# Gated linear attention, second head pair: mix-gate, SiLU and operand-split work regrouped by token half, with the hand-off to the output projection

A Trainium2 kernel in raw Bass, reviewed for correctness before it was run.

## The reference

~~~python
import jax, jax.numpy as jnp
from jax import lax
import numpy as np
D_MODEL = 1024
BATCH = 1
SEQ = 1024
DEPTH = 1
CHUNK = 64
Q_BLOCK = 128
SB_HEADS = 8
SB_HEAD_DIM = D_MODEL // SB_HEADS
SB_WIDTH = SB_HEADS * SB_HEAD_DIM
RET_HEADS = 4
RET_KEY_DIM = D_MODEL // RET_HEADS
RET_VAL_DIM = D_MODEL // RET_HEADS
RET_QK_WIDTH = RET_HEADS * RET_KEY_DIM
RET_WIDTH = RET_HEADS * RET_VAL_DIM
ROPE_BASE = 10000.0
EPS = 1e-6
SPLIT_SIZES = (SB_WIDTH, SB_WIDTH, SB_WIDTH, SB_WIDTH,
               RET_QK_WIDTH, RET_QK_WIDTH, RET_WIDTH, RET_WIDTH,
               D_MODEL, D_MODEL)
IN_COLS = sum(SPLIT_SIZES)
SPLIT_POINTS = tuple(int(v) for v in np.cumsum(SPLIT_SIZES)[:-1])
def rms_norm(x, gain):
    xf = x.astype(jnp.float32)
    y = xf * lax.rsqrt(jnp.mean(xf * xf, axis=-1, keepdims=True) + EPS)
    return (y * gain.astype(jnp.float32)).astype(x.dtype)
def split_heads(t, n_heads):
    b, s, w = t.shape
    return t.reshape(b, s, n_heads, w // n_heads).transpose(0, 2, 1, 3)
def merge_heads(t):
    b, h, s, d = t.shape
    return t.transpose(0, 2, 1, 3).reshape(b, s, h * d)
def rotary(t):
    s, d = t.shape[2], t.shape[3]
    inv_freq = ROPE_BASE ** (-jnp.arange(0, d, 2, dtype=jnp.float32) / d)
    ang = jnp.arange(s, dtype=jnp.float32)[:, None] * inv_freq[None, :]
    cos, sin = jnp.cos(ang), jnp.sin(ang)
    tf = t.astype(jnp.float32)
    t1, t2 = tf[..., : d // 2], tf[..., d // 2:]
    out = jnp.concatenate([t1 * cos - t2 * sin, t1 * sin + t2 * cos], axis=-1)
    return out.astype(t.dtype)
def stick_breaking_attention(q, k, v):
    b, h, s, d = q.shape
    nb = s // Q_BLOCK
    qb = q.reshape(b, h, nb, Q_BLOCK, d).transpose(2, 0, 1, 3, 4)
    kpos = jnp.arange(s)
    scale = d ** -0.5
    def block(args):
        qi, i = args
        z = jnp.einsum('bhqd,bhkd->bhqk', qi, k).astype(jnp.float32) * scale
        qpos = i * Q_BLOCK + jnp.arange(Q_BLOCK)
        mask = kpos[None, :] < qpos[:, None]
        log_keep = jnp.where(mask, jax.nn.log_sigmoid(-z), 0.0)
        suffix = lax.cumsum(log_keep, axis=3, reverse=True) - log_keep
        w = jnp.where(mask, jnp.exp(jax.nn.log_sigmoid(z) + suffix), 0.0)
        return jnp.einsum('bhqk,bhkd->bhqd', w.astype(v.dtype), v)
    out = lax.map(block, (qb, jnp.arange(nb)))
    return out.transpose(1, 2, 0, 3, 4).reshape(b, h, s, d)
def chunkwise_retention(q, k, v):
    dtype = v.dtype
    q, k, v = (a.astype(jnp.float32) for a in (q, k, v))
    b, h, s, dk = q.shape
    dv = v.shape[-1]
    n = s // CHUNK
    log_gamma = jnp.log1p(-jnp.exp2(-5.0 - jnp.arange(h, dtype=jnp.float32)))
    qc = q.reshape(b, h, n, CHUNK, dk)
    kc = k.reshape(b, h, n, CHUNK, dk)
    vc = v.reshape(b, h, n, CHUNK, dv)
    idx = jnp.arange(CHUNK, dtype=jnp.float32)
    intra_decay = jnp.exp(log_gamma[:, None, None] * jnp.abs(idx[:, None] - idx[None, :]))
    scores = jnp.einsum('bhnqd,bhnkd->bhnqk', qc, kc) * intra_decay[None, :, None]
    intra = jnp.einsum('bhnqk,bhnke->bhnqe', scores, vc)
    q_decay = jnp.exp(log_gamma[:, None] * (idx + 1.0))[None, :, :, None]
    k_decay = jnp.exp(log_gamma[:, None] * (CHUNK - 1.0 - idx))[None, :, :, None]
    chunk_decay = jnp.exp(log_gamma * CHUNK)[None, :, None, None]
    def step(state, inp):
        qi, ki, vi = inp
        out = jnp.einsum('bhqd,bhde->bhqe', qi * q_decay, state)
        state = state * chunk_decay + jnp.einsum('bhkd,bhke->bhde', ki * k_decay, vi)
        return state, out
    init = jnp.zeros((b, h, dk, dv), jnp.float32)
    xs = (qc.transpose(2, 0, 1, 3, 4), kc.transpose(2, 0, 1, 3, 4), vc.transpose(2, 0, 1, 3, 4))
    _, inter = lax.scan(step, init, xs)
    out = intra + inter.transpose(1, 2, 0, 3, 4)
    return out.reshape(b, h, s, dv).astype(dtype)
def first_inputs(seed: int = 0) -> dict:
    key = jax.random.key(seed)
    ks = jax.random.split(key, 10)
    f32 = jnp.float32
    x = jax.random.normal(ks[0], (BATCH, SEQ, D_MODEL), f32)
    norm_gain = 1.0 + 0.05 * jax.random.normal(ks[1], (DEPTH, D_MODEL), f32)
    w_in = jax.random.normal(ks[2], (DEPTH, D_MODEL, IN_COLS), f32) * D_MODEL ** -0.5
    b_merge = 0.01 * jax.random.normal(ks[3], (DEPTH, 2, D_MODEL), f32)
    sb_q_gain = 1.0 + 0.05 * jax.random.normal(ks[4], (DEPTH, SB_HEAD_DIM), f32)
    sb_k_gain = 1.0 + 0.05 * jax.random.normal(ks[5], (DEPTH, SB_HEAD_DIM), f32)
    ret_out_gain = 1.0 + 0.05 * jax.random.normal(ks[6], (DEPTH, RET_HEADS, RET_VAL_DIM), f32)
    w_branch_sb = jax.random.normal(ks[7], (DEPTH, SB_WIDTH, D_MODEL), f32) * SB_WIDTH ** -0.5
    w_branch_ret = jax.random.normal(ks[8], (DEPTH, RET_WIDTH, D_MODEL), f32) * RET_WIDTH ** -0.5
    w_out = jax.random.normal(ks[9], (DEPTH, D_MODEL, D_MODEL), f32) * D_MODEL ** -0.5
    return {"x": x, "norm_gain": norm_gain, "w_in": w_in, "b_merge": b_merge,
            "sb_q_gain": sb_q_gain, "sb_k_gain": sb_k_gain, "ret_out_gain": ret_out_gain,
            "w_branch_sb": w_branch_sb, "w_branch_ret": w_branch_ret, "w_out": w_out}
def first_block(x, norm_gain, w_in, b_merge, sb_q_gain, sb_k_gain, ret_out_gain,
              w_branch_sb, w_branch_ret, w_out):
    for layer in range(DEPTH):
        h = rms_norm(x, norm_gain[layer])
        proj = jnp.einsum('bsd,dc->bsc', h, w_in[layer])
        (sb_q, sb_k, sb_v, sb_g, r_q, r_k, r_v, r_g, m_sb, m_ret) = jnp.split(proj, SPLIT_POINTS, axis=-1)
        qa = rms_norm(split_heads(sb_q, SB_HEADS), sb_q_gain[layer])
        ka = rms_norm(split_heads(sb_k, SB_HEADS), sb_k_gain[layer])
        va = split_heads(sb_v, SB_HEADS)
        out_a = merge_heads(stick_breaking_attention(qa, ka, va)) * jax.nn.silu(sb_g)
        qb = rotary(split_heads(r_q, RET_HEADS))
        kb = rotary(split_heads(r_k, RET_HEADS)) * (RET_KEY_DIM ** -0.5)
        vb = split_heads(r_v, RET_HEADS)
        ret = chunkwise_retention(qb, kb, vb)
        ret = rms_norm(ret, ret_out_gain[layer][None, :, None, :])
        out_b = merge_heads(ret) * jax.nn.silu(r_g)
        p_a = jnp.einsum('bsw,wd->bsd', out_a, w_branch_sb[layer])
        p_b = jnp.einsum('bsw,wd->bsd', out_b, w_branch_ret[layer])
        merged = (jax.nn.sigmoid(m_sb + b_merge[layer, 0]) * p_a
                  + jax.nn.sigmoid(m_ret + b_merge[layer, 1]) * p_b)
        x = x + jnp.einsum('bsd,de->bse', merged, w_out[layer])
    return x
N_META = 16
D_MIX = D_MODEL
GLA_HEADS = 4
GLA_DK = D_MIX // 4 // GLA_HEADS
GLA_DV = D_MIX // 2 // GLA_HEADS
GLA_RANK = 16
GLA_TAU = 16.0
GLA_CHUNK = 64
GLA_PAD = GLA_CHUNK - N_META
SWA_HEADS = 8
SWA_KV_HEADS = 2
SWA_GROUP = SWA_HEADS // SWA_KV_HEADS
SWA_HD = D_MIX // 2 // SWA_HEADS
SWA_WINDOW = 128
SWA_BLOCK = 128
ROPE_DIM = SWA_HD // 4
ROPE_THETA = 500000.0
D_FF = 4 * D_MODEL
EPS_2 = 1e-5
IN_SIZES = (GLA_HEADS * GLA_DK,
            GLA_HEADS * GLA_DK,
            GLA_HEADS * GLA_DV,
            GLA_HEADS * GLA_DV,
            GLA_RANK,
            SWA_HEADS * SWA_HD,
            SWA_KV_HEADS * SWA_HD,
            SWA_KV_HEADS * SWA_HD)
D_IN = sum(IN_SIZES)
def rmsnorm(x, w):
    xf = x.astype(jnp.float32)
    y = xf * lax.rsqrt(jnp.mean(jnp.square(xf), axis=-1, keepdims=True) + EPS_2)
    return (y * w.astype(jnp.float32)).astype(x.dtype)
def partial_rope(x, pos):
    inv_freq = 1.0 / (ROPE_THETA ** (jnp.arange(0, ROPE_DIM, 2, dtype=jnp.float32) / ROPE_DIM))
    ang = pos.astype(jnp.float32)[:, None] * inv_freq[None, :]
    ang = jnp.concatenate([ang, ang], axis=-1)[:, None, :]
    cos, sin = jnp.cos(ang), jnp.sin(ang)
    xr = x[..., :ROPE_DIM].astype(jnp.float32)
    half = ROPE_DIM // 2
    rot = jnp.concatenate([-xr[..., half:], xr[..., :half]], axis=-1)
    xr = (xr * cos + rot * sin).astype(x.dtype)
    return jnp.concatenate([xr, x[..., ROPE_DIM:]], axis=-1)
def gla_chunk_step(S, inp):
    q, k, v, g = inp
    b = jnp.cumsum(g, axis=2)
    causal = jnp.tril(jnp.ones((GLA_CHUNK, GLA_CHUNK), dtype=bool))
    diff = b[:, :, :, None, :] - b[:, :, None, :, :]
    decay = jnp.exp(jnp.where(causal[None, None, :, :, None], diff, -jnp.inf))
    A = jnp.einsum('bhid,bhjd,bhijd->bhij', q, k, decay)
    o = (jnp.einsum('bhij,bhjv->bhiv', A, v)
         + jnp.einsum('bhid,bhdv->bhiv', q * jnp.exp(b), S))
    b_last = b[:, :, -1:, :]
    S = (jnp.exp(b_last[:, :, 0, :])[..., None] * S
         + jnp.einsum('bhjd,bhjv->bhdv', k * jnp.exp(b_last - b), v))
    return S, o
def gla_mixer(q, k, v, r, lr, w_gate_up, b_gate, gla_norm_w):
    B, L, _ = q.shape
    dtype = q.dtype
    g = jax.nn.log_sigmoid((lr @ w_gate_up + b_gate).astype(jnp.float32)) / GLA_TAU
    q = q.astype(jnp.float32).reshape(B, L, GLA_HEADS, GLA_DK) * (GLA_DK ** -0.5)
    k = k.astype(jnp.float32).reshape(B, L, GLA_HEADS, GLA_DK)
    v = v.astype(jnp.float32).reshape(B, L, GLA_HEADS, GLA_DV)
    g = g.reshape(B, L, GLA_HEADS, GLA_DK)
    pad = ((0, 0), (GLA_PAD, 0), (0, 0), (0, 0))
    Lp = L + GLA_PAD
    n_chunks = Lp // GLA_CHUNK
    def to_chunks(t):
        t = jnp.pad(t, pad).reshape(B, n_chunks, GLA_CHUNK, GLA_HEADS, t.shape[-1])
        return t.transpose(1, 0, 3, 2, 4)
    S0 = jnp.zeros((B, GLA_HEADS, GLA_DK, GLA_DV), jnp.float32)
    _, o = lax.scan(gla_chunk_step, S0, (to_chunks(q), to_chunks(k), to_chunks(v), to_chunks(g)))
    o = o.transpose(1, 0, 3, 2, 4).reshape(B, Lp, GLA_HEADS, GLA_DV)[:, GLA_PAD:]
    o = rmsnorm(o.astype(dtype), gla_norm_w)
    o = o * jax.nn.silu(r.reshape(B, L, GLA_HEADS, GLA_DV))
    return o.reshape(B, L, GLA_HEADS * GLA_DV)
def sink_softmax(scores, sink):
    sink_b = jnp.broadcast_to(sink, scores.shape[:-1] + (1,))
    p = jax.nn.softmax(jnp.concatenate([scores, sink_b], axis=-1), axis=-1)
    return p[..., :-1]
def swa_mixer(q, k, v, sinks, pos):
    B, L, _ = q.shape
    dtype = q.dtype
    q = partial_rope(q.reshape(B, L, SWA_HEADS, SWA_HD), pos) * (SWA_HD ** -0.5)
    k = partial_rope(k.reshape(B, L, SWA_KV_HEADS, SWA_HD), pos)
    v = v.reshape(B, L, SWA_KV_HEADS, SWA_HD)
    q = q.reshape(B, L, SWA_KV_HEADS, SWA_GROUP, SWA_HD)
    qm, qr = q[:, :N_META], q[:, N_META:]
    km, kr = k[:, :N_META], k[:, N_META:]
    vm, vr = v[:, :N_META], v[:, N_META:]
    sink = sinks.astype(jnp.float32).reshape(SWA_KV_HEADS, SWA_GROUP)
    sm = jnp.einsum('bqkgd,bjkd->bkgqj', qm, km).astype(jnp.float32)
    mmask = jnp.tril(jnp.ones((N_META, N_META), dtype=bool))
    pm = sink_softmax(jnp.where(mmask, sm, -jnp.inf), sink[None, :, :, None, None])
    om = jnp.einsum('bkgqj,bjkd->bqkgd', pm.astype(dtype), vm).reshape(B, N_META, SWA_HEADS * SWA_HD)
    S = L - N_META
    nb = S // SWA_BLOCK
    qb = qr.reshape(B, nb, SWA_BLOCK, SWA_KV_HEADS, SWA_GROUP, SWA_HD)
    def band(t):
        cur = t.reshape(B, nb, SWA_BLOCK, SWA_KV_HEADS, SWA_HD)
        prev = jnp.pad(t, ((0, 0), (SWA_BLOCK, 0), (0, 0), (0, 0)))[:, :S]
        prev = prev.reshape(B, nb, SWA_BLOCK, SWA_KV_HEADS, SWA_HD)
        return jnp.concatenate([prev, cur], axis=2)
    kw, vw = band(kr), band(vr)
    s_meta = jnp.einsum('bnqkgd,bjkd->bnkgqj', qb, km).astype(jnp.float32)
    s_win = jnp.einsum('bnqkgd,bnjkd->bnkgqj', qb, kw).astype(jnp.float32)
    rr = jnp.arange(SWA_BLOCK)[:, None]
    jj = jnp.arange(2 * SWA_BLOCK)[None, :]
    dist = SWA_BLOCK + rr - jj
    in_band = (dist >= 0) & (dist < SWA_WINDOW)
    blk = jnp.arange(nb)[:, None, None]
    wmask = in_band[None] & ((blk > 0) | (jj[None] >= SWA_BLOCK))
    s_win = jnp.where(wmask[None, :, None, None], s_win, -jnp.inf)
    p = sink_softmax(jnp.concatenate([s_meta, s_win], axis=-1),
                     sink[None, None, :, :, None, None]).astype(dtype)
    orr = (jnp.einsum('bnkgqj,bjkd->bnqkgd', p[..., :N_META], vm)
           + jnp.einsum('bnkgqj,bnjkd->bnqkgd', p[..., N_META:], vw))
    orr = orr.reshape(B, S, SWA_HEADS * SWA_HD)
    return jnp.concatenate([om, orr], axis=1)
def hybrid_layer(h, pos, norm_mix_w, w_in, w_gate_up, b_gate, gla_norm_w, sinks,
                 w_out, norm_ff_w, w_ff1, w_ff2):
    u = rmsnorm(h, norm_mix_w)
    proj = u @ w_in
    split_points = np.cumsum(IN_SIZES)[:-1].tolist()
    gq, gk, gv, gr, glr, sq, sk, sv = jnp.split(proj, split_points, axis=-1)
    o_gla = gla_mixer(gq, gk, gv, gr, glr, w_gate_up, b_gate, gla_norm_w)
    o_swa = swa_mixer(sq, sk, sv, sinks, pos)
    h = h + jnp.concatenate([o_gla, o_swa], axis=-1) @ w_out
    f = rmsnorm(h, norm_ff_w)
    return h + jnp.square(jax.nn.relu(f @ w_ff1)) @ w_ff2
def second_inputs(seed: int = 0) -> dict:
    key = jax.random.key(seed)
    ks = jax.random.split(key, 14)
    f32 = jnp.float32
    nrm = lambda k, shape, s: jax.random.normal(k, shape, f32) * s
    return {
        "x": nrm(ks[0], (BATCH, SEQ, D_MODEL), 1.0),
        "meta_tokens": nrm(ks[1], (N_META, D_MODEL), 1.0),
        "norm_mix_w": 1.0 + nrm(ks[2], (DEPTH, D_MODEL), 0.02),
        "w_in": nrm(ks[3], (DEPTH, D_MODEL, D_IN), D_MODEL ** -0.5),
        "w_gate_up": nrm(ks[4], (DEPTH, GLA_RANK, GLA_HEADS * GLA_DK), GLA_RANK ** -0.5),
        "b_gate": nrm(ks[5], (DEPTH, GLA_HEADS * GLA_DK), 0.1),
        "gla_norm_w": 1.0 + nrm(ks[6], (DEPTH, GLA_DV), 0.02),
        "sinks": nrm(ks[7], (DEPTH, SWA_HEADS), 1.0),
        "w_out": nrm(ks[8], (DEPTH, D_MIX, D_MODEL), D_MIX ** -0.5),
        "norm_ff_w": 1.0 + nrm(ks[9], (DEPTH, D_MODEL), 0.02),
        "w_ff1": nrm(ks[10], (DEPTH, D_MODEL, D_FF), D_MODEL ** -0.5),
        "w_ff2": nrm(ks[11], (DEPTH, D_FF, D_MODEL), D_FF ** -0.5),
        "final_norm_w": 1.0 + nrm(ks[12], (D_MODEL,), 0.02),
    }
def second_block(x, meta_tokens, norm_mix_w, w_in, w_gate_up, b_gate, gla_norm_w, sinks,
              w_out, norm_ff_w, w_ff1, w_ff2, final_norm_w):
    B = x.shape[0]
    meta = jnp.broadcast_to(meta_tokens[None].astype(x.dtype), (B, N_META, D_MODEL))
    h = jnp.concatenate([meta, x], axis=1)
    pos = jnp.arange(h.shape[1], dtype=jnp.int32)
    for layer in range(DEPTH):
        h = hybrid_layer(h, pos, norm_mix_w[layer], w_in[layer], w_gate_up[layer], b_gate[layer],
                         gla_norm_w[layer], sinks[layer], w_out[layer], norm_ff_w[layer],
                         w_ff1[layer], w_ff2[layer])
    return rmsnorm(h, final_norm_w)[:, N_META:]
def setup_inputs(seed=0):
    out = dict(first_inputs(seed))
    for name, value in second_inputs(seed + 1).items():
        if name != "x":
            out[name + "_2"] = value
    return out
def reference(
    x, norm_gain, w_in, b_merge, sb_q_gain, sb_k_gain, ret_out_gain, w_branch_sb, w_branch_ret,
    w_out, meta_tokens_2, norm_mix_w_2, w_in_2, w_gate_up_2, b_gate_2, gla_norm_w_2, sinks_2,
    w_out_2, norm_ff_w_2, w_ff1_2, w_ff2_2, final_norm_w_2,
):
    x = first_block(
        x, norm_gain, w_in, b_merge, sb_q_gain, sb_k_gain, ret_out_gain, w_branch_sb,
        w_branch_ret, w_out,
    )
    return second_block(
        x, meta_tokens_2, norm_mix_w_2, w_in_2, w_gate_up_2, b_gate_2, gla_norm_w_2, sinks_2,
        w_out_2, norm_ff_w_2, w_ff1_2, w_ff2_2, final_norm_w_2,
    )
_drawn_inputs = setup_inputs
def setup_inputs(seed=0):
    import zlib
    import numpy as np
    out = dict(_drawn_inputs(seed))
    spreads = {}
    factors = {'b_merge': 8.0,
     'sb_q_gain': 8.0,
     'sb_k_gain': 8.0,
     'ret_out_gain': 2.82,
     'norm_mix_w_2': 3.441,
     'b_gate_2': 3.183,
     'gla_norm_w_2': 6.839,
     'sinks_2': 64.0,
     'norm_ff_w_2': 10.416,
     'final_norm_w_2': 8.049}
    for name, (base, spread) in spreads.items():
        noise = np.random.default_rng([zlib.crc32(name.encode()), seed]).standard_normal(out[name].shape)
        drawn = base * np.exp(spread * noise) if base else spread * noise
        out[name] = __import__('jax').numpy.asarray(drawn.astype(out[name].dtype))
    for name, factor in factors.items():
        out[name] = (out[name] * factor).astype(out[name].dtype)
    return out
~~~

## The kernel before

This version passed the check below.

Parts that the change does not touch are left out, as marked.

~~~python
import numpy as np
import concourse.bass as bass
from concourse import mybir
from contextlib import ExitStack
SEQ, DM = 1024, 1024
P = 128
KT = DM // P
TT = SEQ // P
HALF = 512
BC = 256
META = 16
NT = SEQ + META
SB_HEADS, RET_HEADS = 8, 4
GLA_LEVELS = (64, 32, 16, 8, 4, 2, 1, 0)
KEYS = 2 * P + META
NEG = -1.0e30
LOG_EXP = "natural_log_exp_and_others"
CLAMP = 40.0
def shape_tables():
    f = np.float32
    t = np.arange(SEQ, dtype=f)
    inv = (f(10000.0) ** (-np.arange(0, 256, 2, dtype=f) / f(256))).astype(f)
# ... lines 23 to 55 left out
def build(nc, x, norm_gain, w_in, b_merge, sb_q_gain, sb_k_gain, ret_out_gain, w_branch_sb, w_branch_ret, w_out,
# ... lines 57 to 59 left out
    ACT, ALU, AX = mybir.ActivationFunctionType, mybir.AluOpType, mybir.AxisListType
# ... lines 61 to 74 left out
    NB = [at(f"nb{j}", [P, HALF]) for j in range(4)]
# ... lines 76 to 83 left out
    OUT = at("out_t", [P, KT, SEQ])
# ... lines 85 to 94 left out
    XT = [work(f"xt{u}", [P, DM]) for u in range(4)]
    XS = [work(f"xs{u}", [P, DM]) for u in range(4)]
# ... lines 97 to 99 left out
    Q = work("q", [P, 2, SEQ])
    K = work("k", [P, 2, SEQ])
    V = work("v", [P, TT, BC])
    L = [work(f"l{u}", [P, SEQ]) for u in range(2)]
    R = [work(f"r{u}", [P, SEQ]) for u in range(2)]
    C = [work(f"c{u}", [P, SEQ]) for u in range(2)]
    WT = [work(f"wt{u}", [P, TT, 2 * P]) for u in range(2)]
# ... lines 107 to 112 left out
    RQ = work("rq", [P, 2, SEQ])
    RK = work("rk", [P, 2, SEQ])
    RV = work("rv", [P, TT, BC])
# ... lines 116 to 118 left out
    AT = [work(f"at{u}", [P, SEQ]) for u in range(2)]
    RT = [work(f"rt{u}", [P, HALF]) for u in range(4)]
    pos[0] = work_at + 64 * 1024
    XB = [work(f"xb{u}", [P, 2, BC]) for u in range(2)]
    pos[0] = work_at
    SQ = work("sq", [P, 4, SEQ])
    SK = work("sk", [P, 2, NT])
    SV = work("sv", [P, TT, 2, 192])
    SVM = work("svm", [META, 2, 192])
# ... lines 128 to 134 left out
    SS = [work(f"ss{u}", [P, 4, KEYS]) for u in range(3)]
    SKR = at("skr", [P, NT], off=sbuf_at)
    PR = [work(f"pr{u}", [P, HALF]) for u in range(2)]
    SM = work("sm", [P, 3, 4, 4])
    KMT = work("kmt", [META, P])
    KMR = work("kmr", [P, META])
    PT = [[at(f"pt{u}{c}", [P, HALF], off=out_at + (3 * u + c) * HALF * 4) for c in range(3)] for u in range(2)]
    pos[0] = work_at
    GQ = work("gq", [P, 2, SEQ])
    GK = work("gk", [P, 2, NT])
    GB = work("gb", [P, 2, NT])
    GV = work("gv", [P, TT, 512])
    GVM = work("gvm", [META, 512])
    lr_at = pos[0]
    LR = work("lr", [16, NT])
    KTK = at("ktk", [P, TT, P], off=lr_at)
    wgu = work("wgu", [16, 256])
    lvl = work("lvl", [P, len(GLA_LEVELS), P])
    AA = work("aa", [P, TT * 2, P])
    e_at = pos[0]
    GE = work("ge", [P, SEQ])
    restart = work("restart", [P, SEQ])
    GS = [at(f"gs{u}", [P, 256], off=pos[0] - SEQ * 4 + u * 1024) for u in range(2)]
    KTM = at("ktm", [META, P], off=pos[0] - SEQ * 4 + 2048)
    GT = [at(f"gt{u}", [P, HALF], off=out_at + u * HALF * 4) for u in range(2)]
    QE = [at("qe0", [P, SEQ], off=out_at + 2 * SEQ * 4), at("qe1", [P, SEQ], off=nb_at)]
    KE = [at("ke0", [P, SEQ], off=out_at + 3 * SEQ * 4), at("ke1", [P, SEQ], off=nb_at + SEQ * 4)]
    GD = work("gd", [P, 16])
    KEM = work("kem", [P, META])
# ... lines 164 to 166 left out
    FS = [work(f"fs{u}", [P, HALF]) for u in range(2)]
    YB = [at(f"yb{u}", [P, DM], off=a_at + u * DM * 4) for u in range(4)]
    GF = at("gf", [P, DM], off=a_at + 4 * DM * 4)
    ctx = ExitStack()
    with ctx:
        ps = ctx.enter_context(nc.psum_tensor("ps", [P, 8, HALF], f32))
# ... lines 173 to 175 left out
        def sem(name):
            return ctx.enter_context(nc.semaphore(name))
# ... lines 178 to 185 left out
        pa_d = nc.dram_tensor("gated_pa", (P, KT, SEQ), f32, kind="Internal").ap()
        x1_d = nc.dram_tensor("x1_saved", (SEQ, DM), f32, kind="Internal").ap()
        CREDIT = 8
# ... lines 189 to 198 left out
        PAIRS = [(S, step(S)[0], step(S)[1] // 2) for S in range(2, 2 * TT) if S % 4 >= 2]
        pair_after = {S: q for q, (S, _, _) in enumerate(PAIRS)}
        PASSES = 3 * KT
# ... lines 202 to 211 left out
        MIX_GROUPS = (slice(4, 8), slice(0, 2), slice(2, 4))
# ... lines 213 to 323 left out
        def level_keep(dve, p, v):
            for h in range(2):
                U = 2 * v + h
# ... lines 327 to 334 left out
        RET_GATE = (6, 7, 4, 5)
# ... lines 336 to 419 left out
        COLS = {}
# ... lines 421 to 428 left out
        NROWS = r0
# ... lines 430 to 484 left out
        def _(pool):
# ... lines 486 to 526 left out
            for dst, src in ((wgu[:, :], w_gate_up_2[0]), (lvl[:, :, :], tab["levels"]), (restart[:, :], tab["restart"])):
                pool.dma_start(dst, src).then_inc(gla_in, 16)
            pool.memset(AA[:, :, :], 0.0).then_inc(aa_zero, 1)
            pool.wait_ge(go_done, TT)
            pool.memset(AA[:, :, :], 0.0).then_inc(aa_zero, 1)
            pool.wait_ge(go_kept, 8)
            pool.dma_start(G1[:, :], norm_ff_w_2[0, :].partition_broadcast(P)).then_inc(n3.gain, 16)
            with pool.Fori(0, 2) as i:
                for s in range(2):
# ... lines 536 to 541 left out
        def _(act):
            act.preload_act_table_set(LOG_EXP)
            n1.act(act)
            def plain_keep(n, j, dst):
                act.wait_ge(gp_done, done(n, j))
                act.activation(dst, bank[j], ACT.Copy).then_inc(kept[j], 1)
            def gates(n, e, func, table, bias=lambda j: 0.0, outputs=range(4), banks=range(4)):
                act.preload_act_table_set(table)
                for j in outputs:
                    act.wait_ge(gp_done, done(n, j))
                    act.activation(NB[j][:, :], bank[banks[j]], func, bias=bias(j)).then_inc(e if e else kept[j], 1)
                act.preload_act_table_set(LOG_EXP)
            split_hi(act, L1, 0)
            with act.Fori(0, 4) as i:
# ... lines 556 to 568 left out
                for j in range(1, 4):
                    plain_keep(n + 2, j, V[:, 2 * j:2 * j + 2, :].rearrange("p a b -> p (a b)"))
                def softplus_terms(S, between=None):
                    w = step_w(S)
                    act.wait_ge(m_ready, 16 * i + S + 1)
# ... lines 574 to 585 left out
                def keep_gate(j):
                    act.wait_ge(gp_done, done(n + 3, j))
                    act.activation(NB[j][:, :], bank[3], ACT.Copy).then_inc(g_raw, 1)
                softplus_terms(0)
                softplus_terms(1)
# ... lines 591 to 605 left out
                for j in range(4):
                    act.activation(NB[j][:, :], NB[j][:, :], ACT.Silu).then_inc(e1, 1)
                act.preload_act_table_set(LOG_EXP)
            def branch(b, B):
# ... lines 610 to 613 left out
                for k in range(KT):
                    act.activation(S_hi[:, k, :], OUT[:, k, :], ACT.Copy).then_inc(s_hi[b], 1)
                with act.Fori(0, 4) as i:
                    n = B + 2 * i
# ... lines 618 to 643 left out
            for k in range(6):
                act.activation(A_hi[:, k, META:NT], OUT[:, k, :], ACT.Copy).then_inc(m_hi, 1)
            for j in range(4):
                th, ct = j // 2, j % 2
# ... lines 648 to 654 left out
            for b in range(2):
                n = L6 + b
                split_hi(act, n + 1, (b + 1) % 2)
                for j in range(4):
                    act.wait_ge(gp_done, done(n, j))
                    act.activation(NB[j][:, :], bank[j], ACT.Copy, scale=0.125).then_inc(q_raw, 1)
            n = L6 + 2
            split_hi(act, n + 1, 1)
# ... lines 663 to 665 left out
            for j in range(4):
                act.wait_ge(gp_done, done(n, j))
                act.activation(NB[j][:, :], bank[j], ACT.Copy).then_inc(kept[j] if j % 2 else q_raw, 1)
                if j == 1:
                    act.wait_ge(km_turned, 1)
# ... lines 671 to 720 left out
            def level_exp(p, v):
                act.wait_ge(ge_sub, 9 * p + v + 1)
                act.activation(GE[:, :], GE[:, :], ACT.Abs)
                act.drain()
                act.activation(GE[:, :], GE[:, :], ACT.Exp, scale=-1.0 / 16).then_inc(ge_exp, 1)
            level_exp(0, 0)
            for b in range(2):
                n = L6 + 6 + b
                split_hi(act, n + 1, (b + 1) % 2)
                for j in range(4):
                    plain_keep(n, j, GV[:, 2 * j:2 * j + 2, b * BC:(b + 1) * BC])
                act.wait_ge(extra, 4 + b)
                act.activation(GVM[:, b * BC:(b + 1) * BC], bank[7][0:META, 0:BC], ACT.Copy).then_inc(extra_kept, 1)
            NL = len(GLA_LEVELS)
            def keep_mix_gate(p, j):
                act.wait_ge(gp_done, done(L6 + 8 + p, j))
                act.activation(mix_gate(p, j), as_gate(p, bank[0 + j % 2 if p and j >= 2 else 6 + j % 2]), ACT.Copy).then_inc(mg_raw, 1)
            def mix_gates_after(p, v):
                for j in range(4):
                    if (mix_upto[p][v - 1] if v else 0) < PASSES * (j + 1) <= mix_upto[p][v]:
                        keep_mix_gate(p, j)
            def silu_mix_gates(p):
                g = OUT[:, 0:2, :] if p == 0 else GV[:, :, 0:BC]
                act.drain()
                act.preload_act_table_set("silu_and_others")
                act.activation(g, g, ACT.Silu).then_inc(mg_ok, 1)
                act.preload_act_table_set(LOG_EXP)
            def mix_hi(th, g):
                k = MIX_GROUPS[g]
                act.activation(A_hi[:, k, META + th * HALF:META + (th + 1) * HALF], OUT[:, k, th * HALF:(th + 1) * HALF],
                               ACT.Copy).then_inc(c_hi, 1)
            for p in range(2):
                for v in range(1, NL - 1):
                    level_exp(p, v)
                    if p == 0 or v >= 2:
                        mix_gates_after(p, v - 1)
                    if v == 4:
                        split_hi(act, L6 + 9 + p, (p + 1) % 2)
                act.wait_ge(ge_sub, 9 * p + NL)
                act.activation(GE[:, :], GB[:, p, META:NT], ACT.Exp, scale=-1.0 / 16)
                act.activation(GD[:, 2:2 + TT], GB[:, p, META + P - 1:NT:P], ACT.Exp, scale=-1.0 / 16).then_inc(ge_exp, 1)
                act.wait_ge(ge_sub, 9 * p + NL + 1)
                act.activation(KEM[:, :], KEM[:, :], ACT.Exp, scale=1.0 / 16)
                act.activation(GE[:, :], GE[:, :], ACT.Exp, scale=1.0 / 16).then_inc(ge_exp, 1)
                mix_gates_after(p, NL - 2)
                mix_gates_after(p, NL - 1)
                act.wait_ge(kt_done, p + 1)
                act.activation(KTK[:, :, :], wide(6).rearrange("p (t c) -> p t c", c=P), ACT.Copy)
                act.activation(KTM[:, :], bank[2][0:META, 0:P], ACT.Copy).then_inc(kt_ok, 1)
                if p == 0:
                    level_exp(1, 0)
                    silu_mix_gates(0)
                else:
                    mix_hi(0, 0)
                    mix_hi(0, 1)
                act.wait_ge(go_done, TT * p + TT)
                for j in range(4):
                    gn.act_square(act, bank[4 + j], j)
                if p:
                    keep_mix_gate(1, 2)
                for j in range(4):
                    gn.act_rstd(act, 4 * p + j + 1, j, bank[2 + j % 2], 128, 1e-5)
            keep_mix_gate(1, 3)
            silu_mix_gates(1)
            mix_hi(1, 0)
            mix_hi(1, 1)
            act.wait_ge(go_kept, 8)
            mix_hi(0, 2)
            mix_hi(1, 2)
            for b in range(1, 4):
                split_hi(act, L7 + b, b % 2)
            n3.act(act, lambda: split_hi(act, L8, 0))
            def ff_turn(i, last):
                n = L8 + 8 * i
                for b in range(4):
                    split_hi(act, n + b + 1, (b + 1) % 2)
                    for j in range(4):
                        th, ct = j // 2, j % 2
                        act.wait_ge(gp_done, done(n + b, j))
                        act.activation(NB[j][:, :], bank[j], ACT.Relu)
                        act.drain()
                        act.activation(F_hi[:, 2 * b + ct, th * HALF:(th + 1) * HALF], NB[j][:, :], ACT.Square).then_inc(f_hi, 1)
                for b in range(4):
                    if not last or b < 3:
                        split_hi(act, n + 4 + b + 1, (b + 1) % 2)
            with act.Fori(0, 3) as i:
                ff_turn(i, False)
            ff_turn(3, True)
            for t in range(TT):
                u = t % 4
                act.wait_ge(kept[t // 2], kept_by(L8 + 31))
# ... lines 812 to 819 left out
        def _(dve):
# ... lines 821 to 826 left out
            g = COLS["q_gain"]
            dve.tensor_scalar(cols[:, g:g + 1], cols[:, g:g + 1], P ** -0.5, None, ALU.mult).then_inc(const_ok, 1)
            n1.dve(dve)
            def silu_gate(n, i, e, outputs=range(4)):
                for j in outputs:
                    th, ct = j // 2, j % 2
                    dst = OUT[:, ds(2 * i + ct, 1), th * HALF:(th + 1) * HALF].rearrange("p a b -> p (a b)")
                    dve.wait_ge(e, 4 * i + j + 1)
                    dve.tensor_tensor(dst, dst, NB[j][:, :], ALU.mult).then_inc(gated if e is e1 else kept[j], 1)
            split_lo(dve, L1, 0)
            with dve.Fori(0, 4) as i:
                n = L1 + 4 * i
                for m in range(8):
# ... lines 840 to 842 left out
                    th, ct = j // 2, j % 2
                    dve.wait_ge(hn.rs, 8 * i + m + 1)
                    g = COLS["q_gain"] if m < 4 else COLS["k_gain"]
                    dve.scalar_tensor_tensor((Q if m < 4 else K)[:, ct, th * HALF:(th + 1) * HALF], bank[j], cols[:, g:g + 1],
                                             NB[j][:, :], ALU.mult, ALU.mult).then_inc(kept[j], 1)
                split_lo(dve, n + 3, 1)
                def clamp(S):
                    w = step_w(S)
                    dve.wait_ge(z_done, 16 * i + S + 1)
                    dve.tensor_scalar(L[S % 2][:, 0:w], wide(4 + 2 * (S % 2), w), CLAMP, None, ALU.min).then_inc(m_ready, 1)
                def keep_second(S):
                    c, qt = step(S)
# ... lines 855 to 894 left out
            def branch(b, B):
                for k in range(KT):
                    dve.wait_ge(s_hi[b], k + 1)
                    dve.tensor_tensor(S_lo[:, k, :], OUT[:, k, :], S_hi[:, k, :].bitcast(f32), ALU.subtract).then_inc(s_lo[b], 1)
                def turn(i, first, last=False):
                    n = B + 2 * i
# ... lines 901 to 907 left out
                    for j in range(4):
# ... lines 909 to 911 left out
                        if b == 0:
                            if not first or j >= 2:
                                dve.wait_ge(pa_stored[j % 2], 32 * i + 16 * (j // 2))
                            dve.tensor_tensor(stage[j % 2][:, :], bank[j], NB[j][:, :], ALU.mult).then_inc(kept[j], 1)
                        else:
                            dst = OUT[:, ds(2 * i + ct, 1), th * HALF:(th + 1) * HALF].rearrange("p a b -> p (a b)")
                            dve.tensor_tensor(NB[j][:, :], bank[j], NB[j][:, :], ALU.mult)
                            dve.drain()
                            dve.tensor_tensor(dst, dst, NB[j][:, :], ALU.add).then_inc(kept[j], 1)
                            if last and j % 2:
                                for c in range(2):
# ... lines 923 to 934 left out
            with dve.Fori(0, 4) as i:
                n = L3 + 4 * i
                for b, dst in enumerate((RQ, RK)):
                    split_lo(dve, n + b + 1, (b + 1) % 2)
                    for th in range(2):
# ... lines 940 to 943 left out
                        dve.tensor_tensor(RT[1][:, :], t2, s, ALU.mult)
                        dve.tensor_tensor(RT[2][:, :], t1, s, ALU.mult).then_inc(kept[2 * th], 1)
                        dve.tensor_tensor(RT[3][:, :], t2, c, ALU.mult).then_inc(kept[2 * th + 1], 1)
                        dve.drain()
                        dve.tensor_tensor(dst[:, 0, th * HALF:(th + 1) * HALF], RT[0][:, :], RT[1][:, :], ALU.subtract)
                        dve.tensor_tensor(dst[:, 1, th * HALF:(th + 1) * HALF], RT[2][:, :], RT[3][:, :], ALU.add).then_inc(rot_ok, 1)
                        dve.drain()
                split_lo(dve, n + 3, 1)
                dve.wait_ge(dec_in, 16 * i + 16)
                for kb in range(TT):
                    w = SEQ - P * kb
                    dve.wait_ge(a_done, 8 * i + kb + 1)
                    if kb >= 2:
                        dve.wait_ge(rv_part, 8 * i + kb - 1)
                    dve.tensor_tensor(AT[kb % 2][:, 0:w], wide(4 + 2 * (kb % 2), w), decay[:, 0:w], ALU.mult).then_inc(at_ready, 1)
                for j in range(4):
                    th, ct = j // 2, j % 2
                    dve.wait_ge(rn.rs, 2 * i + th + 1)
                    dve.scalar_tensor_tensor(OUT[:, ds(2 * i + ct, 1), th * HALF:(th + 1) * HALF].rearrange("p a b -> p (a b)"), bank[j],
                                             cols[:, ds(2 * i + (COLS["ret_gain"] + ct), 1)], NB[2 * th][:, :],
                                             ALU.mult, ALU.mult).then_inc(ret_kept, 1)
                dve.drain()
                split_lo(dve, n + 4, 0)
                silu_gate(n + 3, i, e3)
            branch(1, B2)
            def residual_blocks(B, again, norm):
                def add(b, j):
                    dve.wait_ge(gp_done, done(B + b, j))
# ... lines 972 to 983 left out
            for b in range(3):
                n = L6 + b
                split_lo(dve, n + 1, (b + 1) % 2)
                for j in range(4 if b < 2 else 3):
# ... lines 988 to 998 left out
                    dve.drain()
                    dve.tensor_tensor(dst, dst, PR[m % 2][:, 0:w], ALU.add).then_inc(kj, 1)
                    m += 1
            def window_front(E):
# ... lines 1003 to 1016 left out
            def window_back(E):
# ... lines 1018 to 1023 left out
                dve.drain()
                dve.tensor_tensor(SS[u][:, :, lo:], SS[u][:, :, lo:], SM[:, u, 3, :].unsqueeze(2).broadcast_to([P, 4, KEYS - lo]), ALU.mult).then_inc(p_ready, 1)
            def window_keep_pt(E):
                dve.wait_ge(t_done, E + 1)
                dve.tensor_copy(PT[E % 2][1][:, :], bank[5]).then_inc(pt_d, 1)
            def window_keep_out(E):
                n, g = E // 2, E % 2
                dve.wait_ge(so_done, E + 1)
                dve.tensor_copy(OUT[:, 4 + 2 * g:6 + 2 * g, n * P:(n + 1) * P], bank[7][:, 0:2 * P].rearrange("p (a c) -> p a c", a=2)).then_inc(so_kept, 1)
            dve.wait_ge(sk_ok, 6)
            window_front(0)
# ... lines 1035 to 1072 left out
            NL = len(GLA_LEVELS)
# ... lines 1074 to 1077 left out
            def level_operands(p, v):
# ... lines 1079 to 1081 left out
                if p and v == 1:
                    dve.wait_ge(go_kept, 4)
                dve.tensor_tensor(QE[v % 2][:, :], GQ[:, p, :], GE[:, :], ALU.mult)
                dve.tensor_tensor(KE[v % 2][:, :], GK[:, p, META:NT], GE[:, :], ALU.mult).then_inc(qk_ok, 1)
                dve.wait_ge(qk_ok, 7 * p + v + 1)
                if v < NL - 2:
# ... lines 1088 to 1090 left out
            mixed = []
            def mix_lo(th, g):
                mixed.append((th, g))
                k, c = MIX_GROUPS[g], slice(META + th * HALF, META + (th + 1) * HALF)
                dve.wait_ge(c_hi, len(mixed))
                dve.tensor_tensor(A_lo[:, k, c], OUT[:, k, th * HALF:(th + 1) * HALF], A_hi[:, k, c].bitcast(f32),
                                  ALU.subtract).then_inc(c_lo, 1)
            from_ref(0, GLA_LEVELS[0])
            split_lo(dve, L6 + 7, 1)
# ... lines 1100 to 1102 left out
            for p in range(2):
# ... lines 1104 to 1120 left out
                dve.drain().then_inc(qe_ok2, 1)
                if p == 0:
                    from_ref(1, GLA_LEVELS[0])
                level_keep(dve, p, NL - 1)
                for t in range(TT):
                    dve.wait_ge(u_done, 8 * p + t + 1)
                    if t >= 2:
                        dve.wait_ge(go_done, 8 * p + t - 1)
                    if t == 0:
                        dve.tensor_copy(GS[0][:, :], bank[2 + t % 2][:, 0:256]).then_inc(st_ok, 1)
                    else:
                        dve.scalar_tensor_tensor(GS[t % 2][:, :], GS[(t - 1) % 2][:, :], GD[:, 1 + t:2 + t], bank[2 + t % 2][:, 0:256],
                                                 ALU.mult, ALU.add).then_inc(st_ok, 1)
                    dve.wait_ge(st_ok, 8 * p + t + 1)
                if p == 0:
                    level_operands(1, 0)
                    dve.wait_ge(aa_zero, 2)
                    level_keep(dve, 1, 0)
                if p:
                    mix_lo(0, 0)
                    mix_lo(0, 1)
                dve.wait_ge(mg_ok, p + 1)
                for j in range(4):
                    h, th = j // 2, j % 2
                    dve.wait_ge(gn.rs, 4 * p + j + 1)
                    dve.scalar_tensor_tensor(NB[j][:, :], bank[4 + j], cols[:, COLS["gla_gain"]:COLS["gla_gain"] + 1], NB[j][:, :],
                                             ALU.mult, ALU.mult)
                    dve.drain()
                    dst = OUT[:, 2 * p + h, th * HALF:(th + 1) * HALF]
                    dve.tensor_tensor(as_gate(p, dst), as_gate(p, NB[j][:, :]), mix_gate(p, 2 * th + h), ALU.mult).then_inc(go_kept, 1)
                for j in range(4):
                    dve.sem_inc(kept[j], 1)
            for th, g in ((1, 0), (1, 1), (0, 2), (1, 2)):
                mix_lo(th, g)
            residual_blocks(L7, x1_in, n3)
            def ff_turn(i, last):
                n = L8 + 8 * i
                for b in range(4):
                    split_lo(dve, n + b + 1, (b + 1) % 2)
                    for j in range(4):
                        th, ct = j // 2, j % 2
                        dve.wait_ge(f_hi, 16 * i + 4 * b + j + 1)
                        dve.tensor_tensor(FS[j % 2][:, :], NB[j][:, :], NB[j][:, :], ALU.mult)
                        dve.drain()
                        dve.tensor_tensor(F_lo[:, 2 * b + ct, th * HALF:(th + 1) * HALF], FS[j % 2][:, :],
                                          F_hi[:, 2 * b + ct, th * HALF:(th + 1) * HALF].bitcast(f32), ALU.subtract).then_inc(kept[j], 1)
                for b in range(4):
                    if not last or b < 3:
                        split_lo(dve, n + 4 + b + 1, (b + 1) % 2)
                    for j in range(4):
                        dve.wait_ge(gp_done, done(n + 4 + b, j))
                        h = X1[:, 2 * j:2 * j + 2, b * BC:(b + 1) * BC]
                        dve.tensor_tensor(h, bank[j].rearrange("p (a c) -> p a c", a=2), h, ALU.add).then_inc(kept[j], 1)
                        if last and b == 3 and j:
                            final_scale(2 * j - 2)
                            final_scale(2 * j - 1)
            def final_scale(t):
                if t == 0:
                    dve.wait_ge(fin_gain, 16)
                dve.wait_ge(fin_rstd, t + 1)
                dve.scalar_tensor_tensor(YB[t % 4][:, :], X1[:, t, :], stats[:, t:t + 1], GF[:, :], ALU.mult, ALU.mult).then_inc(fin_ok, 1)
            with dve.Fori(0, 3) as i:
                ff_turn(i, False)
# ... lines 1184 to 1187 left out
        def _(pe):
# ... lines 1189 to 1195 left out
            with pe.Fori(0, 4) as i:
                n = L1 + 4 * i
                def head_sums(m):
                    pe.wait_ge(hn.sq, 8 * i + m + 1)
                    pe.matmul(bank[4 + m % 2], ones[:, :], NB[m % 4][:, :], start=True, stop=True).then_inc(hn.ss, 1)
                gemm(pe, n, 0, A_hi, A_lo, False, between=lambda j: j and head_sums(j - 1))
                gemm(pe, n + 1, 1, A_hi, A_lo, False, between=lambda j: head_sums(j + 3))
# ... lines 1203 to 1205 left out
                def scores(S):
# ... lines 1207 to 1214 left out
                    z = wide(4 + 2 * (S % 2))[:, w - P:w]
                    pe.matmul(z, ident[:, :], causal[:, :], start=False, stop=True).then_inc(z_done, 1)
                def turn(S):
                    pe.wait_ge(wgt, 16 * i + S + 1)
# ... lines 1219 to 1272 left out
            with pe.Fori(0, 4) as i:
# ... lines 1274 to 1296 left out
                                             AT[kb % 2][:, lo - kb * P:hi - kb * P], start=(kb == 0), stop=(kb == 4 * th + 3))
                    last.then_inc(rv_part, 1)
                scores(0)
                scores(1)
                for j in range(4):
                    pe.wait_ge(kept[j], kept_by(n + 2))
                for kb in range(TT):
                    weigh(kb)
                    if kb < TT - 2:
                        scores(kb + 2)
                def head_sums(j):
                    if j:
                        return
                    for th in range(2):
                        pe.wait_ge(rn.sq, 4 * i + 2 * th + 2)
                        for c in range(2):
                            last = pe.matmul(bank[4 + th], ones[:, :], NB[2 * th + c][:, :], start=(c == 0), stop=(c == 1))
                        last.then_inc(rn.ss, 1)
                gemm(pe, n + 3, 1, A_hi, A_lo, False, between=head_sums, banks=RET_GATE,
                     before=lambda j: j >= 2 and pe.wait_ge(rn.rs, 2 * i + j - 1))
            branch(1, B2)
            def residual_blocks(B, low, parts, norm):
                gemm(pe, B, 0, A_hi, A_lo, True, before=lambda j: j % 2 == 0 and pe.wait_ge(low, parts[j // 2]))
                gemm(pe, B + 1, 1, A_hi, A_lo, True)
                gemm(pe, B + 2, 0, A_hi, A_lo, True)
                if norm.m:
                    norm.turn(pe, -1)
                gemm(pe, B + 3, 1, A_hi, A_lo, True, between=lambda j: norm.pe_between(pe, j))
            residual_blocks(L5, m_lo, (8, 10), n2)
            def small(out_ap, parts):
                for k in range(KT):
                    for g, (a, b) in enumerate(parts(k)):
                        last = pe.matmul(out_ap, a, b, start=(k == 0 and g == 0), stop=(k == KT - 1 and g == 2))
                return last
            def meta_rows(out_ap, s, lo):
                c = slice(lo, lo + P)
                return small(out_ap, lambda k: ((W_hi[s][:, k, c], A_hi[:, k, 0:META]), (W_hi[s][:, k, c], A_lo[:, k, 0:META]),
                                                (W_lo[s][:, k, c], A_hi[:, k, 0:META])))
            def meta_tokens(out_ap, s, lo, hi):
                c = slice(lo, hi)
                return small(out_ap, lambda k: ((A_hi[:, k, 0:P], W_hi[s][:, k, c]), (A_hi[:, k, 0:P], W_lo[s][:, k, c]),
                                                (A_lo[:, k, 0:P], W_hi[s][:, k, c])))
            def rope_product(m, src, w=HALF):
                if m < 10:
                    pe.wait_ge(q_raw, m + 1)
                if m >= 2:
                    n_, j_ = divmod(m - 2, 4)
                    pe.wait_ge(kept[j_], kept_by(L6 + n_))
                pe.matmul(bank[4 + m % 2][:, 0:w], rot[:, :], src, start=True, stop=True).then_inc(q_rot, 1)
            def after_norm(norm, j):
                if j % 2 == 0:
                    pe.wait_ge(norm.lo, norm.m + 4 + 2 * j)
            def first_window_rows(j):
                if j == 0:
# ... lines 1351 to 1385 left out
            for g in range(2):
                for c, (lo, hi) in enumerate(((META, META + HALF), (META + HALF, NT), (0, META))):
                    if 3 * g + c >= 4:
                        pe.wait_ge(sk_ok, 3 * g + c - 3)
                    pe.matmul(bank[(3 * g + c) % 4][:, 0:hi - lo], dup[:, g, :], SKR[:, lo:hi], start=True, stop=True).then_inc(dup_done, 1)
            pe.wait_ge(sk_ok, 6)
            def window_scores(E):
# ... lines 1393 to 1467 left out
            for m, (c, lo, hi) in enumerate([(c, lo, hi) for c in range(2) for lo, hi in ((META, META + HALF), (META + HALF, NT), (0, META))]):
                if m >= 2:
                    pe.wait_ge(gx_l, m - 1)
                pe.matmul(bank[4 + m % 2][:, 0:hi - lo], wgu[:, c * P:(c + 1) * P], LR[:, lo:hi], start=True, stop=True).then_inc(gx_done, 1)
            for b in range(2):
                if b:
# ... lines 1474 to 1480 left out
            NL = len(GLA_LEVELS)
            def level(p, v):
                if v < NL - 1:
                    pe.wait_ge(qk_ok, 7 * p + v + 1)
                for h in range(2):
                    U = 2 * v + h
# ... lines 1487 to 1495 left out
                    last.then_inc(lv_done, 1)
            def mix_gate_part(p, first, last_):
                for m in range(first, last_):
                    j, r_ = divmod(m, PASSES)
# ... lines 1500 to 1503 left out
                    elif r_ == 0 and (p == 0 or j == 1):
                        pe.wait_ge(mg_raw, 4 * p + max(j - 1, 1))
                    w, a = ((W_hi, A_hi), (W_hi, A_lo), (W_lo, A_hi))[g]
                    b = j % 2 if p and j >= 2 else 6 + j % 2
# ... lines 1508 to 1511 left out
            def level_and_gate(p, v):
                level(p, v)
                mix_gate_part(p, mix_upto[p][v - 1] if v else 0, mix_upto[p][v])
            def gla_sums(p, j):
                pe.wait_ge(gn.sq, 4 * p + j + 1)
                if j >= 2:
                    pe.wait_ge(gn.rs, 4 * p + j - 1)
                pe.matmul(bank[2 + j % 2], ones[:, :], NB[j][:, :], start=True, stop=True).then_inc(gn.ss, 1)
            level_and_gate(0, 0)
            for p in range(2):
                if p:
                    pe.wait_ge(go_kept, 4)
                for v in range(1, NL):
                    level_and_gate(p, v)
                pe.wait_ge(lv_kept, 16 * p + 2 * NL - 2)
                pe.wait_ge(mg_raw, (4, 6)[p])
                pe.wait_ge(qe_ok2, p + 1)
                for t in range(TT):
# ... lines 1530 to 1532 left out
                def update(t):
                    if t >= 2:
                        pe.wait_ge(st_ok, 8 * p + t - 1)
                    if t == 0:
                        pe.matmul(bank[2][:, 0:256], KTM[:, :], GVM[:, p * 256:(p + 1) * 256], start=True, stop=True).then_inc(u_done, 1)
                    else:
                        pe.matmul(bank[2 + t % 2][:, 0:256], KTK[:, t - 1, :], GV[:, t - 1, p * 256:(p + 1) * 256], start=True, stop=True).then_inc(u_done, 1)
                update(0)
                for t in range(TT):
                    if t < TT - 1:
                        update(t + 1)
                    pe.wait_ge(st_ok, 8 * p + t + 1)
                    if t == 0:
                        pe.wait_ge(lv_kept, 16 * p + 2 * NL)
                    for h in range(2):
                        half = slice(64 * h, 64 * h + 64)
                        o = bank[4 + 2 * h + t // 4][:, (t % 4) * P:(t % 4 + 1) * P]
                        pe.matmul(o, GV[:, t, (2 * p + h) * P:(2 * p + h + 1) * P], AA[:, TT * h + t, :], start=True, stop=False)
                        last = pe.matmul(o, GS[t % 2][half, h * P:(h + 1) * P], QE[1][half, t * P:(t + 1) * P], start=False, stop=True)
                    last.then_inc(go_done, 1)
                if p == 0:
                    pe.wait_ge(st_ok, TT)
                    level(1, 0)
                    pe.wait_ge(lv_kept, 2 * NL + 2)
                    for j in range(4):
                        gla_sums(0, j)
            for j in range(2):
                mix_gate_part(1, PASSES * (2 + j), PASSES * (3 + j))
                gla_sums(1, 2 * j)
                gla_sums(1, 2 * j + 1)
            residual_blocks(L7, c_lo, (5, 6), n3)
            def ff_turn(i, first):
                n = L8 + 8 * i
                for b in range(4):
                    if first and b == 0:
                        gemm(pe, n, 0, A_hi, A_lo, False, between=lambda j: j == 0 and n3.pe_between(pe, 4),
                             before=lambda j: after_norm(n3, j))
                    else:
                        gemm(pe, n + b, b % 2, A_hi, A_lo, False)
                def hidden_ready(j):
                    if j % 2 == 0:
                        pe.wait_ge(kept[j + 1], kept_by(n + 3))
                for b in range(4):
                    gemm(pe, n + 4 + b, b % 2, F_hi, F_lo, True, before=hidden_ready if b == 0 else None)
            ff_turn(0, True)
            with pe.Fori(1, 4) as i:
                ff_turn(i, False)
_INS = ["x", "norm_gain", "w_in", "b_merge", "sb_q_gain", "sb_k_gain", "ret_out_gain", "w_branch_sb", "w_branch_ret", "w_out",
        "meta_tokens_2", "norm_mix_w_2", "w_in_2", "w_gate_up_2", "b_gate_2", "gla_norm_w_2", "sinks_2", "w_out_2",
        "norm_ff_w_2", "w_ff1_2", "w_ff2_2", "final_norm_w_2"]
def kernel(**inputs):
    import concourse.bacc as bacc
# ... lines 1585 to 1587 left out
    for name in _INS:
        a = np.ascontiguousarray(inputs[name])
        arrays["in_" + name] = a
        args[name] = nc.dram_tensor("in_" + name, a.shape, mybir.dt.from_np(a.dtype), kind="ExternalInput").ap()
    for name, a in shape_tables().items():
        arrays["tab_" + name] = a
        tab[name] = nc.dram_tensor("tab_" + name, a.shape, mybir.dt.from_np(a.dtype), kind="ExternalInput").ap()
    out = nc.dram_tensor("out", (1, SEQ, DM), mybir.dt.float32, kind="ExternalOutput").ap()
# ... lines 1596 to 1599 left out
~~~

## The change

The tail of the gated-linear-attention stage is reorganised so that the first 512 tokens of the second head pair finish early. Their gates go through SiLU, multiply the normalised outputs and are split into high and low operands while the tensor engine is still computing the last gate of the other half. The first two blocks of the output projection can then start after three operand splits instead of five, with explicit waits guarding the PSUM banks that the remaining gate and the norm sums still occupy. The SiLU table is loaded once for the whole tail.

~~~diff
--- before.py
+++ after.py
@@ -738,14 +738,11 @@
             def mix_gates_after(p, v):
                 for j in range(4):
                     if (mix_upto[p][v - 1] if v else 0) < PASSES * (j + 1) <= mix_upto[p][v]:
                         keep_mix_gate(p, j)
-            def silu_mix_gates(p):
-                g = OUT[:, 0:2, :] if p == 0 else GV[:, :, 0:BC]
+            def silu_mix_gates(g):
                 act.drain()
-                act.preload_act_table_set("silu_and_others")
                 act.activation(g, g, ACT.Silu).then_inc(mg_ok, 1)
-                act.preload_act_table_set(LOG_EXP)
             def mix_hi(th, g):
                 k = MIX_GROUPS[g]
                 act.activation(A_hi[:, k, META + th * HALF:META + (th + 1) * HALF], OUT[:, k, th * HALF:(th + 1) * HALF],
                                ACT.Copy).then_inc(c_hi, 1)
@@ -768,9 +765,11 @@
                 act.activation(KTK[:, :, :], wide(6).rearrange("p (t c) -> p t c", c=P), ACT.Copy)
                 act.activation(KTM[:, :], bank[2][0:META, 0:P], ACT.Copy).then_inc(kt_ok, 1)
                 if p == 0:
                     level_exp(1, 0)
-                    silu_mix_gates(0)
+                    act.preload_act_table_set("silu_and_others")
+                    silu_mix_gates(OUT[:, 0:2, :])
+                    act.preload_act_table_set(LOG_EXP)
                 else:
                     mix_hi(0, 0)
                     mix_hi(0, 1)
                 act.wait_ge(go_done, TT * p + TT)
@@ -779,15 +778,19 @@
                 if p:
                     keep_mix_gate(1, 2)
                 for j in range(4):
                     gn.act_rstd(act, 4 * p + j + 1, j, bank[2 + j % 2], 128, 1e-5)
+            act.preload_act_table_set("silu_and_others")
+            silu_mix_gates(GV[:, 0:4, 0:BC])
+            act.wait_ge(go_kept, 6)
+            mix_hi(0, 2)
             keep_mix_gate(1, 3)
-            silu_mix_gates(1)
+            silu_mix_gates(GV[:, 4:8, 0:BC])
             mix_hi(1, 0)
             mix_hi(1, 1)
             act.wait_ge(go_kept, 8)
-            mix_hi(0, 2)
             mix_hi(1, 2)
+            act.preload_act_table_set(LOG_EXP)
             for b in range(1, 4):
                 split_hi(act, L7 + b, b % 2)
             n3.act(act, lambda: split_hi(act, L8, 0))
             def ff_turn(i, last):
@@ -1138,21 +1141,25 @@
                     level_keep(dve, 1, 0)
                 if p:
                     mix_lo(0, 0)
                     mix_lo(0, 1)
-                dve.wait_ge(mg_ok, p + 1)
                 for j in range(4):
-                    h, th = j // 2, j % 2
                     dve.wait_ge(gn.rs, 4 * p + j + 1)
                     dve.scalar_tensor_tensor(NB[j][:, :], bank[4 + j], cols[:, COLS["gla_gain"]:COLS["gla_gain"] + 1], NB[j][:, :],
                                              ALU.mult, ALU.mult)
-                    dve.drain()
-                    dst = OUT[:, 2 * p + h, th * HALF:(th + 1) * HALF]
-                    dve.tensor_tensor(as_gate(p, dst), as_gate(p, NB[j][:, :]), mix_gate(p, 2 * th + h), ALU.mult).then_inc(go_kept, 1)
-                for j in range(4):
-                    dve.sem_inc(kept[j], 1)
-            for th, g in ((1, 0), (1, 1), (0, 2), (1, 2)):
-                mix_lo(th, g)
+                dve.drain()
+                for th in range(2):
+                    dve.wait_ge(mg_ok, 1 if p == 0 else 2 + th)
+                    for h in range(2):
+                        dst = OUT[:, 2 * p + h, th * HALF:(th + 1) * HALF]
+                        dve.tensor_tensor(as_gate(p, dst), as_gate(p, NB[2 * h + th][:, :]), mix_gate(p, 2 * th + h), ALU.mult).then_inc(go_kept, 1)
+                    if th == 0:
+                        for j in range(4):
+                            dve.sem_inc(kept[j], 1)
+                        if p:
+                            mix_lo(0, 2)
+            for g in range(3):
+                mix_lo(1, g)
             residual_blocks(L7, x1_in, n3)
             def ff_turn(i, last):
                 n = L8 + 8 * i
                 for b in range(4):
@@ -1314,10 +1321,15 @@
                         last.then_inc(rn.ss, 1)
                 gemm(pe, n + 3, 1, A_hi, A_lo, False, between=head_sums, banks=RET_GATE,
                      before=lambda j: j >= 2 and pe.wait_ge(rn.rs, 2 * i + j - 1))
             branch(1, B2)
-            def residual_blocks(B, low, parts, norm):
-                gemm(pe, B, 0, A_hi, A_lo, True, before=lambda j: j % 2 == 0 and pe.wait_ge(low, parts[j // 2]))
+            def residual_blocks(B, low, parts, norm, banks_free=None):
+                def operand_ready(j):
+                    if j % 2 == 0:
+                        pe.wait_ge(low, parts[j // 2])
+                    if banks_free:
+                        banks_free(j)
+                gemm(pe, B, 0, A_hi, A_lo, True, before=operand_ready)
                 gemm(pe, B + 1, 1, A_hi, A_lo, True)
                 gemm(pe, B + 2, 0, A_hi, A_lo, True)
                 if norm.m:
                     norm.turn(pe, -1)
@@ -1555,13 +1567,22 @@
                     level(1, 0)
                     pe.wait_ge(lv_kept, 2 * NL + 2)
                     for j in range(4):
                         gla_sums(0, j)
-            for j in range(2):
-                mix_gate_part(1, PASSES * (2 + j), PASSES * (3 + j))
-                gla_sums(1, 2 * j)
-                gla_sums(1, 2 * j + 1)
-            residual_blocks(L7, c_lo, (5, 6), n3)
+            mix_gate_part(1, 2 * PASSES, 3 * PASSES)
+            gla_sums(1, 0)
+            gla_sums(1, 1)
+            mix_gate_part(1, 3 * PASSES, 3 * PASSES + PASSES // 2)
+            gla_sums(1, 2)
+            gla_sums(1, 3)
+            mix_gate_part(1, 3 * PASSES + PASSES // 2, 4 * PASSES)
+            pe.wait_ge(mg_raw, 7)
+            def mix_banks_free(j):
+                if j == 1:
+                    pe.wait_ge(mg_raw, 8)
+                if j == 2:
+                    pe.wait_ge(gn.rs, 8)
+            residual_blocks(L7, c_lo, (3, 6), n3, mix_banks_free)
             def ff_turn(i, first):
                 n = L8 + 8 * i
                 for b in range(4):
                     if first and b == 0:
~~~

## The check

The check is the build for the chip, then a run in the instruction-level simulator with its race detector on. The run must end, and the outputs must be finite and agree with the reference within bounds. The ways it can end:

A. it passes
B. a data race: two accesses to the same memory (SBUF, PSUM or DRAM) that nothing orders, a PSUM bank conflict among them
C. a semaphore race: a wait that different increments can meet, or an increment or clear that is not ordered with a wait and can change what the wait sees
D. deadlock or hang: instructions wait on each other for ever, whether the build finds the cycle, the simulator stops, or the run times out
E. NaN or inf turns up in an output or on the way
F. wrong values: finite, but they differ from the reference by more than the check allows
G. a read of memory that was never written or still holds another tile's data, or an access out of bounds
H. the build refuses the kernel: no space, an operand or instruction that the hardware rules do not allow, or a check of the builder such as low-precision accumulation
I. the chip stops the program with an error

## The review, before the run

**Deadlock, traced for p = 1.**
- PE runs gate 2, sums 0 and 1, half of gate 3, sums 2 and 3, then the rest of gate 3.
- ACT runs the squares, `keep_mix_gate(1, 2)`, four rstds, SiLU of `GV[:, 0:4]`, `wait_ge(go_kept, 6)`, `mix_hi(0, 2)`, then `keep_mix_gate(1, 3)`.
- Sums 2 and 3 wait for `gn.rs` 5 and 6. Those need only sums 0 and 1, which PE has already issued.
- DVE needs `gn.rs` 8 and then `mg_ok` 2. ACT supplies both before it waits for `go_kept` 6.
- DVE's `mix_lo(0, 2)` needs `c_hi` 3, which follows `go_kept` 6. DVE's second half needs `mg_ok` 3, which needs PE's gate 3. PE finishes that gate without waiting for DVE's gating products. No cycle.

**Counts.**
- `mg_ok`: one increment for p = 0 and two for p = 1. Waits are 1, 2, 3.
- `go_kept`: 4 + 4. The order is now (th, h), so 6 means both heads of half 0, exactly what `mix_hi(0, 2)` reads: `OUT[:, 2:4, 0:512]`.
- `c_hi` on ACT: (0,0), (0,1), (0,2), (1,0), (1,1), (1,2). The DVE list `mixed` has the same order, so `len(mixed)` matches.
- `c_lo` 3 covers all three groups of half 0 and 6 covers half 1, so `(3, 6)` is right for j = 0, 1 and j = 2, 3.
- `kept[j]`: still one increment per p, all from DVE.

**A_hi and A_lo rewritten while PE reads them.** Gate 3 reads columns of half 1. `mix_hi(0, 2)` and `mix_lo(0, 2)` write columns of half 0, whose readers (gates 0 and 1) were kept earlier in ACT order. `mix_hi(1, ·)` follows `keep_mix_gate(1, 3)`, which waits for the end of gate 3; `mix_lo(1, ·)` follows through `c_hi`. The old code already overlapped half-0 writes with half-1 gates.

**PSUM banks of the projection.**
- Bank 0 held gate 2; `pe.wait_ge(mg_raw, 7)` covers ACT's read.
- Bank 1 held gate 3; `mg_raw` 8 is awaited at j = 1.
- Banks 2 and 3 held the sums; `gn.rs` 8 is awaited at j = 2.
- These waits matter because `kept[j]` now rises before gate 3 is kept.
- DVE's reads of banks 4 to 7 all precede the `kept` increments.
- Gate 3's accumulation stays open in bank 1 across sums in banks 2 and 3. The PSUM page of the Trainium skill says a start flag clears only its own bank, so the partial sum survives.

**NB and the gates.**
- The four scaled results sit in `NB[0..3]`; one `dve.drain()` precedes their reads. `NB[2 * h + th]` equals the old index j.
- `QE[1]`/`KE[1]` share `NB`, but DVE rewrites them for p = 1 only after `go_kept` 4.
- `QE[0]`/`KE[0]` share `OUT[:, 2:4]`; PE finished with them before `go_done` 16.
- For p = 0 the gating is in place in `OUT[:, 0:2]`, so the order change is harmless.
- Each SiLU has a drain after the copies that fill its region.
- `mix_lo(0, 2)` reads data DVE has just written. The trip through `go_kept` 6 and `c_hi` 3 orders it.

**Activation table.** Between the two preloads only Silu and Copy run. The ScalarE activation page of the Trainium skill lists copy as a filler in every set. `LOG_EXP` is restored before `n3.act`.

**Split gate.** `mix_gate_part` is already called with cuts inside a gate's 24 passes, from `mix_upto`. Cutting at 84 introduces no new start condition.

**Least trust.** The early `kept[j]` increment no longer means that DVE has finished the second half. A hidden transfer, such as the load of `X1`, would race if it used `kept` to mean that the gates in `GV` were free. The visible pool code uses `go_kept` 8 for its post-gating transfer, and that still means everything is done. The visible PE user, `gemm` at L7, has its own added bank waits.

Chances: A 0.84, B 0.07, C 0.02, D 0.03, E 0.01, F 0.02, G 0.005, H 0.004, I 0.001.

Forecast: A.

## The result

The version passed the check.

## Which parts matter

Each of these was run through the same check:

- the change without its part at lines 1318 to 1563 (from `def residual_blocks(B, low, parts, norm):`) of the kernel before: passed the check

## Why

The version passed, and so did the change without its tensor-engine part. Two orderings carry the most risk.

**The loop over waits.**
- On ACT, `act.wait_ge(go_kept, 6)` stands before `keep_mix_gate(1, 3)`.
- On DVE, the sixth `go_kept` needs the wait for `gn.rs` 8 and `mg_ok` 2. ACT issues the four `gn.act_rstd` and the first SiLU before its own wait.
- On PE, `gla_sums(1, 2)` and `gla_sums(1, 3)` stand before the last half of gate 3, and that half needs nothing from DVE's products.

So ACT waits for DVE and DVE for work already issued, and no cycle closes. A slip that placed `act.wait_ge(go_kept, 6)` before the first SiLU would close one between ACT and DVE. Not run.

**Positions instead of names.** `mix_lo` waits for `c_hi` by its place in `mixed`. ACT now issues (0,0), (0,1), (0,2), (1,0), (1,1), (1,2), and DVE issues the same. Had only DVE been reordered, `mix_lo(0, 2)` would pass at `c_hi` 3, which ACT's old order gives at (1,0), while its own `A_hi` group was unwritten. Likewise `go_kept` 6 means both heads of half 0 only because DVE's loop became `for th` outside `for h`. Under the old order it would mean head 0's two halves and nothing of head 1, so head 1's half 0 would not be covered. Head 0's half 1 also needs gate 2's SiLU, which ACT issues only after the wait, so a DVE that waited for that SiLU would hang with ACT. Not run.

**Banks 0 to 3 at the projection.** Before, `kept[j]` rose after `mg_ok` 2, which followed gate 3's copy out of bank 1. Now it rises after half 0, without waiting for that copy.
- `c_lo` 3 comes from `mix_lo(0, 2)`. It follows DVE's wait for `gn.rs` 8, and on ACT `mix_hi(0, 2)` follows `keep_mix_gate(1, 2)`. So `c_lo` 3 already implies `mg_raw` 7 and `gn.rs` 8.
- Nothing of the kind covers gate 3. `if j == 1: pe.wait_ge(mg_raw, 8)` is the wait that the shown lines need; without it PE could write bank 1 while ACT reads it. Not run.

**What the partial run settles.** With the old PE part, PE waits for `c_lo` 5. In the new split order that includes (1,0) and (1,1), whose `mix_hi` follow `keep_mix_gate(1, 3)`. So `mg_raw` 8 is implied and the bank waits are not needed. The ACT and DVE reordering therefore stands by itself, and the added bank waits belong to the lower threshold `(3, 6)`. In that run gate 3 ends before sums 2 and 3, so the split of group (0, 2), which follows `gn.rs` 8, cannot overlap it. Of the two, only the full version lets `mix_hi(0, 2)` run beside the tail of gate 3. It passed, which fits gate 3 reading columns of half 1.

**Not settled.** No run removes a single wait, so their need is read from code. The bodies of `gemm` and `mix_gate` are among the lines left out. That the SiLU slice `GV[:, 0:4, 0:BC]` is gates 0 and 1 rests on the pass and on 4 tiles of 256 columns being 1024 columns, two gates of 512.

## On a chip

A chip run would still have to confirm that Copy is right while the SiLU table set is active; the Trainium skill's "ScalarE: Activation LUTs" says copy is in every set and that a function missing from the active set gives wrong results without a fault. The same-engine hand-off of the four scaled `NB` tiles rests on the explicit `dve.drain()` in the code. No chip run is shown.

## The review in hindsight

The forecast was right. The step that decided it was walking ACT, DVE and PE with counts: `gn.rs` 8 and `mg_ok` 2 come before ACT's wait for `go_kept` 6, and `c_hi` has the same order on both engines.

One real flaw: "These waits matter because `kept[j]` now rises before gate 3 is kept" was said of all the bank waits. It holds for `mg_raw` 8 at j = 1 only. `mg_raw` 7 and `gn.rs` 8 are already implied by `c_lo` 3, through DVE's wait for all four `gn.rs` and through ACT's order, where `keep_mix_gate(1, 2)` precedes `mix_hi(0, 2)`. Following `c_lo` 3 back to its causes would have shown which wait carries the load. The "Least trust" worry about hidden users of `kept` was not borne out by the run.

## What to carry to other kernels

When a consumer's threshold is lowered so that it starts earlier, list what the old, higher count implied besides the data itself, such as a bank already read out. Each lost implication that the consumer still relies on needs another ordering, such as its own wait; here, in the shown lines, it was the copy of gate 3 that lost its cover. When waits count by position, check that the producer and the consumer were reordered together, and say again what each number now means.
